# Ordering of engine accesses to the shared PSUM banks for the attention outputs, the scores and the first square-sum statistic

A Trainium2 kernel in raw Bass, reviewed for correctness before it was run.

## The reference

~~~python
import jax, jax.numpy as jnp
from jax import lax
import numpy as np
D_MODEL = 1024
BATCH = 1
SEQ = 256
DEPTH = 2
HEAD_DIM = 64
N_HEADS = D_MODEL // HEAD_DIM
N_HEADS_MOBA = N_HEADS // 2
N_HEADS_DIL = N_HEADS - N_HEADS_MOBA
D_MOBA = N_HEADS_MOBA * HEAD_DIM
D_DIL = N_HEADS_DIL * HEAD_DIM
D_FF = 4 * D_MODEL
MOBA_BLOCK = 256
MOBA_TOPK = 3
MOBA_Q_BLOCK = 32
DILATED_CONFIGS = ((128, 1), (512, 4), (2048, 16))
DIL_Q_BLOCK = 64
ROPE_THETA = 10000.0
NORM_EPS = 1e-6
NEG_INF = -1e30
kernel_name = "hymba_moba_dilated_hybrid"
def rms_norm(x, g):
    xf = x.astype(jnp.float32)
    y = xf * lax.rsqrt(jnp.mean(xf * xf, axis=-1, keepdims=True) + NORM_EPS)
    return (y * g.astype(jnp.float32)).astype(x.dtype)
def rope_tables(seq):
    inv = 1.0 / (ROPE_THETA ** (jnp.arange(0, HEAD_DIM, 2, dtype=jnp.float32) / HEAD_DIM))
    ang = jnp.arange(seq, dtype=jnp.float32)[:, None] * inv[None, :]
    return jnp.cos(ang), jnp.sin(ang)
def apply_rope(x, cos, sin):
    x1, x2 = jnp.split(x.astype(jnp.float32), 2, axis=-1)
    out = jnp.concatenate([x1 * cos - x2 * sin, x2 * cos + x1 * sin], axis=-1)
    return out.astype(x.dtype)
def split_heads(t, n_heads):
    b, s, _ = t.shape
    return t.reshape(b, s, n_heads, HEAD_DIM).transpose(0, 2, 1, 3)
def merge_heads(t):
    b, h, s, hd = t.shape
    return t.transpose(0, 2, 1, 3).reshape(b, s, h * hd)
def moba_attention(q, k, v):
    b, h, s, hd = q.shape
    nb = -(-s // MOBA_BLOCK)
    pad = nb * MOBA_BLOCK - s
    k_blocks = jnp.pad(k, ((0, 0), (0, 0), (0, pad), (0, 0))).reshape(b, h, nb, MOBA_BLOCK, hd)
    v_blocks = jnp.pad(v, ((0, 0), (0, 0), (0, pad), (0, 0))).reshape(b, h, nb, MOBA_BLOCK, hd)
    k_mean = jnp.mean(k_blocks.astype(jnp.float32), axis=3)
    q_block_id = jnp.arange(s) // MOBA_BLOCK
    gate = jnp.einsum('bhsd,bhnd->bhsn', q.astype(jnp.float32), k_mean)
    past = jnp.arange(nb)[None, :] < q_block_id[:, None]
    gate = jnp.where(past, gate, NEG_INF)
    topk = min(MOBA_TOPK, nb)
    _, sel = lax.top_k(gate, topk)
    sel_valid = sel < q_block_id[:, None]
    gather_blocks = jax.vmap(jax.vmap(lambda blocks, idx: blocks[idx]))
    scale = HEAD_DIM ** -0.5
    def one_block(start):
        qb = lax.dynamic_slice_in_dim(q, start, MOBA_Q_BLOCK, axis=2)
        selb = lax.dynamic_slice_in_dim(sel, start, MOBA_Q_BLOCK, axis=2)
        validb = lax.dynamic_slice_in_dim(sel_valid, start, MOBA_Q_BLOCK, axis=2)
        t = start + jnp.arange(MOBA_Q_BLOCK)
        own = start // MOBA_BLOCK
        k_own = lax.dynamic_index_in_dim(k_blocks, own, axis=2, keepdims=False)
        v_own = lax.dynamic_index_in_dim(v_blocks, own, axis=2, keepdims=False)
        k_sel = gather_blocks(k_blocks, selb)
        v_sel = gather_blocks(v_blocks, selb)
        s_sel = jnp.einsum('bhqd,bhqkjd->bhqkj', qb, k_sel).astype(jnp.float32) * scale
        s_sel = jnp.where(validb[..., None], s_sel, NEG_INF).reshape(b, h, MOBA_Q_BLOCK, topk * MOBA_BLOCK)
        s_own = jnp.einsum('bhqd,bhjd->bhqj', qb, k_own).astype(jnp.float32) * scale
        own_pos = own * MOBA_BLOCK + jnp.arange(MOBA_BLOCK)
        s_own = jnp.where(own_pos[None, :] <= t[:, None], s_own, NEG_INF)
        p = jax.nn.softmax(jnp.concatenate([s_sel, s_own], axis=-1), axis=-1).astype(v.dtype)
        p_sel = p[..., :topk * MOBA_BLOCK].reshape(b, h, MOBA_Q_BLOCK, topk, MOBA_BLOCK)
        p_own = p[..., topk * MOBA_BLOCK:]
        return (jnp.einsum('bhqkj,bhqkjd->bhqd', p_sel, v_sel)
                + jnp.einsum('bhqj,bhjd->bhqd', p_own, v_own))
    starts = jnp.arange(s // MOBA_Q_BLOCK) * MOBA_Q_BLOCK
    out = lax.map(one_block, starts)
    return jnp.moveaxis(out, 0, 2).reshape(b, h, s, hd)
def dilated_attention(q, k, v):
    b, h, s, hd = q.shape
    scale = HEAD_DIM ** -0.5
    def one_block(start):
        qb = lax.dynamic_slice_in_dim(q, start, DIL_Q_BLOCK, axis=2)
        t = start + jnp.arange(DIL_Q_BLOCK)
        outs, lses = [], []
        for window, dilation in DILATED_CONFIGS:
            n_keys = window // dilation + 1
            idx = t[:, None] - dilation * jnp.arange(n_keys)[None, :]
            valid = idx >= 0
            idx = jnp.maximum(idx, 0)
            kg = jnp.take(k, idx, axis=2)
            vg = jnp.take(v, idx, axis=2)
            sc = jnp.einsum('bhqd,bhqnd->bhqn', qb, kg).astype(jnp.float32) * scale
            sc = jnp.where(valid, sc, NEG_INF)
            lse = jax.nn.logsumexp(sc, axis=-1)
            p = jnp.exp(sc - lse[..., None])
            outs.append(jnp.einsum('bhqn,bhqnd->bhqd', p, vg.astype(jnp.float32)))
            lses.append(lse)
        w = jax.nn.softmax(jnp.stack(lses, axis=0), axis=0)
        out = jnp.einsum('gbhq,gbhqd->bhqd', w, jnp.stack(outs, axis=0))
        return out.astype(v.dtype)
    starts = jnp.arange(s // DIL_Q_BLOCK) * DIL_Q_BLOCK
    out = lax.map(one_block, starts)
    return jnp.moveaxis(out, 0, 2).reshape(b, h, s, hd)
def hybrid_layer(x, attn_norm, w_in, moba_out_norm, dil_out_norm, w_out,
                 mlp_norm, w_up, w_down, cos, sin):
    h = rms_norm(x, attn_norm)
    proj = h @ w_in
    qa, ka, va, qd, kd, vd = jnp.split(
        proj, [D_MOBA, 2 * D_MOBA, 3 * D_MOBA, 3 * D_MOBA + D_DIL, 3 * D_MOBA + 2 * D_DIL], axis=-1)
    qa = apply_rope(split_heads(qa, N_HEADS_MOBA), cos, sin)
    ka = apply_rope(split_heads(ka, N_HEADS_MOBA), cos, sin)
    va = split_heads(va, N_HEADS_MOBA)
    qd = apply_rope(split_heads(qd, N_HEADS_DIL), cos, sin)
    kd = apply_rope(split_heads(kd, N_HEADS_DIL), cos, sin)
    vd = split_heads(vd, N_HEADS_DIL)
    out_a = rms_norm(merge_heads(moba_attention(qa, ka, va)), moba_out_norm)
    out_d = rms_norm(merge_heads(dilated_attention(qd, kd, vd)), dil_out_norm)
    x = x + jnp.concatenate([out_a, out_d], axis=-1) @ w_out
    h = rms_norm(x, mlp_norm)
    x = x + jnp.square(jax.nn.relu(h @ w_up)) @ w_down
    return x
def setup_inputs(seed: int = 0) -> dict:
    key = jax.random.key(seed)
    ks = jax.random.split(key, 10)
    f32 = jnp.float32
    return {
        "x": jax.random.normal(ks[0], (BATCH, SEQ, D_MODEL), f32),
        "attn_norm": 1.0 + 0.02 * jax.random.normal(ks[1], (DEPTH, D_MODEL), f32),
        "w_in": jax.random.normal(ks[2], (DEPTH, D_MODEL, 3 * D_MODEL), f32) * D_MODEL ** -0.5,
        "moba_out_norm": 1.0 + 0.02 * jax.random.normal(ks[3], (DEPTH, D_MOBA), f32),
        "dil_out_norm": 1.0 + 0.02 * jax.random.normal(ks[4], (DEPTH, D_DIL), f32),
        "w_out": jax.random.normal(ks[5], (DEPTH, D_MODEL, D_MODEL), f32) * (2 * D_MODEL) ** -0.5,
        "mlp_norm": 1.0 + 0.02 * jax.random.normal(ks[6], (DEPTH, D_MODEL), f32),
        "w_up": jax.random.normal(ks[7], (DEPTH, D_MODEL, D_FF), f32) * D_MODEL ** -0.5,
        "w_down": jax.random.normal(ks[8], (DEPTH, D_FF, D_MODEL), f32) * D_FF ** -0.5,
        "final_norm": 1.0 + 0.02 * jax.random.normal(ks[9], (D_MODEL,), f32),
    }
def reference(x, attn_norm, w_in, moba_out_norm, dil_out_norm, w_out,
              mlp_norm, w_up, w_down, final_norm):
    cos, sin = rope_tables(x.shape[1])
    for l in range(DEPTH):
        x = hybrid_layer(x, attn_norm[l], w_in[l], moba_out_norm[l], dil_out_norm[l], w_out[l],
                         mlp_norm[l], w_up[l], w_down[l], cos, sin)
    return rms_norm(x, final_norm)
_drawn_inputs = setup_inputs
def setup_inputs(seed=0):
    import zlib
    import numpy as np
    out = dict(_drawn_inputs(seed))
    spreads = {}
    factors = {}
    for name, (base, spread) in spreads.items():
        noise = np.random.default_rng([zlib.crc32(name.encode()), seed]).standard_normal(out[name].shape)
        drawn = base * np.exp(spread * noise) if base else spread * noise
        out[name] = __import__('jax').numpy.asarray(drawn.astype(out[name].dtype))
    for name, factor in factors.items():
        out[name] = (out[name] * factor).astype(out[name].dtype)
    return out
~~~

## The kernel before

This version failed with a data race:

~~~text
PsumBankConflict: PSUM bank conflict (core 0): DVE READ(psum) and the earlier Activation READ(psum) both use PSUM bank 7, partitions 0-31, and nothing orders them: the earlier instruction is Activation instruction #54 and engine DVE is only synchronized with Activation instructions through #53. Two engines may not access one 2048-byte PSUM bank within the same 32-partition quadrant at the same time, reads included and whether or not their bytes overlap (here partitions 0-127 on Activation and 0-127 on DVE): the bank is one single-ported RAM per partition and the hardware does not arbitrate. On trn2 the NEFF runs to completion and NRT reports TRAINIUM_NC_ERROR_TYPE_PSUM_COLLISION (NRT_EXEC_COMPLETED_WITH_ERR, code 1004), a colliding read can return corrupted data and a colliding Activation or DVE write is mostly dropped; measured for every pairing of a PE write, an Activation read or write and a DVE read or write in one block, clean across quadrants and across banks. Order the two with a semaphore wait, or put them on different banks. (neuron-cc's scheduler fences such pairs, in a pass concourse does not run; Tile serializes the accesses to each PSUM bank.)
Prior Instruction I-591 : ACT Activation out=[dt.float32@o_sq_set:[[512, 128], [1, 256]]] in=[dt.float32@psum_set+3584:[[4096, 128], [1, 256]], 0, 1, 0] func=ActivationFunctionType.Square  update:S[o_squared]++1
[cut]
~~~

Parts that the change does not touch are left out, as marked.

~~~python
import math
import numpy as np
import concourse.bass as bass
from concourse import mybir
from contextlib import ExitStack
F32 = mybir.dt.float32
F32R = mybir.dt.float32r
BF16 = mybir.dt.bfloat16
ALU = mybir.AluOpType
ACT = mybir.ActivationFunctionType
P = 128
D_MODEL = 1024
SEQ = 256
DEPTH = 2
HEAD_DIM = 64
HALF = HEAD_DIM // 2
N_HEADS = D_MODEL // HEAD_DIM
SET_HEADS = N_HEADS // 2
D_SET = SET_HEADS * HEAD_DIM
D_FF = 4 * D_MODEL
SCALE = HEAD_DIM ** -0.5
DILATED_CONFIGS = ((128, 1), (512, 4), (2048, 16))
ROPE_THETA = 10000.0
NORM_EPS = 1e-6
NEG_INF = -1e30
TOK = SEQ // P
KT = D_MODEL // P
BANK = 512
CHUNK = 2048
UNIT = CHUNK // 2
RING = 4
UNITS_HELD = 2 * RING
GROUPS = 3 * D_MODEL // BANK
IN_CHUNKS = 2 * GROUPS
OUT_CHUNKS = D_MODEL * D_MODEL // (P * CHUNK)
ATT_UNITS = 2 * (IN_CHUNKS + OUT_CHUNKS)
UPS = D_FF // BANK * 2
CHUNKS = IN_CHUNKS + OUT_CHUNKS + 2 * UPS
UNITS = 2 * CHUNKS
FIRST_UP = IN_CHUNKS + OUT_CHUNKS
WARM_UP = 8
HI_AHEAD = 6
LO_AHEAD = 4
VISITS = CHUNKS // RING
MLP_TURNS = (UPS - 2) // 2
SPLIT_TURNS = MLP_TURNS - 1
GROUP_COLUMNS = [3, 4, 5, 0, 1, 2]
ROPE_GROUPS = {0: 0, 1: 1, 3: 2, 4: 3}
V_GROUPS = {2: 0, 5: 1}
QK_AT = {23 + 2 * h if h < 8 else 38 + h: h for h in range(N_HEADS)}
NORM_AT = {s + 1: h for s, h in QK_AT.items()}
PT_AT = {s + 3: h for s, h in QK_AT.items()}
PV_AT = {s + 4: h // 2 for s, h in QK_AT.items() if h % 2 == 1}
EVICT_AT = {s + 1: p for s, p in PV_AT.items()}
QKT_AT = {12: 0, 13: 1, 20: 2, 21: 3, 37: 4, 39: 5, 44: 6, 47: 7}
ROPE_AT = {8 * g + 8: g for g in ROPE_GROUPS}
V_AT = {8 * g + 8: g for g in V_GROUPS}
TAIL = 56
STAT_D = 44
X_AT = {TAIL + n: n for n in range(2 * TOK)}
PAIRS = N_HEADS // 2
SET_PAIRS = PAIRS // 2
SET_ADDS = SET_PAIRS - 1
TR_X, TR_M, TRS = 0, KT, 2 * KT
ST_X, ST_D, ST_A, ST_M, STATS = 0, 1, 2, 3, 4
def hybrid_kernel(nc, x_d, w_in, w_out, w_up, w_down, final_g, gain_rows_d, ident_d, masks_d, rope_d,
                  out_d):
    ctx = ExitStack()
    with ctx:
        def sb(name, shape, dt=F32):
            return ctx.enter_context(nc.sbuf_tensor(name, [P, *shape], dt))
        def sem(name):
            return ctx.enter_context(nc.semaphore(name))
# ... lines 74 to 77 left out
        xt = sb("xt", [KT, 2, SEQ], F32R)
        ot_hi = sb("ot_hi", [KT, SEQ], F32R)
        ot_lo = sb("ot_lo", [KT, SEQ], F32R)
        squares = sb("squares", [TOK, D_MODEL], BF16)
# ... lines 82 to 93 left out
        up_sq = sb("up_sq", [2, SEQ])
        h_hi = ot_hi[:, 0:4, :].rearrange("p (b j) t -> p b j t", b=2)
        h_lo = ot_lo[:, 0:4, :].rearrange("p (b j) t -> p b j t", b=2)
        masks = sb("masks", [2, 2 * P])
# ... lines 98 to 103 left out
        gain_rows = ctx.enter_context(nc.sbuf_tensor("gain_rows", [n_gains, P], F32))
        gains_all = sb("gains_all", [n_gains + layer_gains])
        gains = sb("gains", [layer_gains])
        row_bias = sb("row_bias", [2, TOK])
        row_sum = sb("row_sum", [TOK, N_HEADS])
        row_inv = sb("row_inv", [TOK, N_HEADS])
        sums = sb("sums", [STATS, TOK])
        means = sb("means", [STATS, TOK])
        rstd = sb("rstd", [STATS, TOK])
        powers = sb("powers", [2, TOK])
        ones = sb("ones", [1])
        psum = ctx.enter_context(nc.psum_tensor("psum", [P, 8, BANK], F32))
# ... lines 116 to 144 left out
        summed = sem("summed")
        mean_done = sem("mean_done")
        rstd_done = sem("rstd_done")
        rope_scaled = sem("rope_scaled")
# ... lines 149 to 154 left out
        scored = sem("scored")
        masked = sem("masked")
        exp_done = sem("exp_done")
        inv_done = sem("inv_done")
# ... lines 159 to 161 left out
        pv_done = sem("pv_done")
        o_hi_done = sem("o_hi_done")
        o_split = sem("o_split")
        o_squared = sem("o_squared")
        o_sums_added = sem("o_sums_added")
        o_summed = sem("o_summed")
# ... lines 168 to 186 left out
        def turned_tile(x_or_m, k):
            return x_or_m[k % 4][:, k // 4 * SEQ:(k // 4 + 1) * SEQ]
        def o_tile(p):
            return o_bank[:, p % 2 * SEQ:(p % 2 + 1) * SEQ]
        def o_gain(p):
            column = p + (2 * KT + SET_PAIRS if p < SET_PAIRS else 2 * KT - SET_PAIRS)
            return gains[:, column:column + 1]
# ... lines 194 to 265 left out
        def _(pool):
            pool.memset(powers[:, 0, :], -0.5).then_inc(powers_set, 1)
            pool.memset(powers[:, 1, :], -1.0).then_inc(powers_set, 1)
            pool.memset(ones[:, :], 1.0).then_inc(powers_set, 1)
            def inverse_rms(l, n, width=D_MODEL):
                if n in (ST_X, ST_M):
                    wait_all(pool, (powers_set, 3), (summed, l * 2 + int(n == ST_M) + 2))
                    pool.tensor_scalar(means[:, n, :], sums[:, n, :], 1.0 / width, NORM_EPS,
                                       ALU.mult, ALU.add).then_inc(mean_done, 1)
                pool.wait_ge(mean_done, l * STATS + n + 1)
                pool.tensor_tensor(rstd[:, n, :], means[:, n, :], powers[:, int(n == ST_M), :],
                                   ALU.pow).then_inc(rstd_done, 1)
            def rope_sum(l, j, t):
                pool.wait_ge(rope_terms, l * 8 + 2 * j + t + 1)
                if t == 0:
                    pool.wait_ge(qk_turned, l * 8 + 2 * j + 2)
                pool.tensor_tensor(roped[:, j % 2, t, :], rope_a[:, t, :], rope_b[:, t, :], ALU.add)\
                    .then_inc(rope_done, 1)
            def add_squares(l, p):
                st, n = divmod(p, SET_PAIRS)
                pool.wait_ge(o_squared, l * PAIRS + p + 1)
                before = (l * 2 + st) * SET_ADDS + n - 1
                if before > 0:
                    pool.wait_ge(o_sums_added, before)
                if n == 1 and before > 0:
                    pool.wait_ge(o_summed, l * 2 + st)
                pool.tensor_tensor(o_sum[:, :], o_sq[:, 0, :] if n == 1 else o_sum[:, :], o_sq[:, n % 2, :],
                                   ALU.add).then_inc(o_sums_added, 1)
            for l in range(DEPTH):
                pool.wait_ge(hi_done, l * UNITS + 1)
                pool.tensor_tensor(w_lo[:, 0, BANK:UNIT], raw[:, 0, BANK:UNIT], w_hi[:, 0, BANK:UNIT].bitcast(F32),
                                   ALU.subtract).then_inc(first_lo_half, 1)
                inverse_rms(l, ST_X)
                for j in range(3):
                    for t in range(TOK):
                        rope_sum(l, j, t)
                add_squares(l, 1)
                add_squares(l, 2)
                for t in range(TOK):
                    rope_sum(l, 3, t)
                add_squares(l, 3)
                inverse_rms(l, ST_D)
                for p in range(SET_PAIRS + 1, PAIRS):
                    add_squares(l, p)
                inverse_rms(l, ST_A)
                inverse_rms(l, ST_M)
            for t in range(TOK):
                pool.wait_ge(mean_done, DEPTH * STATS + t + 1)
                pool.tensor_tensor(rstd[:, ST_X, t:t + 1], means[:, ST_X, t:t + 1], powers[:, 0, t:t + 1],
                                   ALU.pow).then_inc(rstd_done, 1)
        @block.scalar
        def _(act):
            act.dma_start(raw[:, 0, 0:BANK], w_in[0, 0:P, GROUP_COLUMNS[0] * BANK:(GROUP_COLUMNS[0] + 1) * BANK])\
                .then_inc(first_ready[0], 16)
            act.dma_start(gain_rows[:, :], gain_rows_d).then_inc(gains_loaded, 16)
            act.wait_ge(powers_set, 3)
            act.activation(squares[:, 0, 0:TOK], powers[:, 0, :], ACT.Copy).then_inc(summed, 1)
            act.sem_inc(qk_copied, 1)
            act.sem_inc(p_copied, 1)
            act.sem_inc(exp_done, 2)
            def hi(l, c, slot, half, seen=None):
                if seen is not None:
                    act.wait_ge(raw_ready[slot], seen)
                act.wait_ge(weights_used, l * UNITS + c * 2 + (half + 1))
                part = slice(half * UNIT, (half + 1) * UNIT)
                act.copy(w_hi[:, slot, part], raw[:, slot, part]).then_inc(hi_done, 1)
            def turned_to_hi(l, n, tile, dst, gain):
                act.wait_ge(turned, l * TRS + n + 1)
                if n == TR_X:
                    act.wait_ge(gains_done, l + 1)
                act.activation(dst, tile, ACT.Copy, scale=gains[:, gain:gain + 1]).then_inc(turned_hi, 1)
            def o_to_hi(l, p):
                act.wait_ge(pv_done, l * N_HEADS + 2 * p + 4)
                act.activation(ot_hi[:, p, :], o_tile(p), ACT.Copy, scale=o_gain(p)).then_inc(o_hi_done, 1)
                added = (l * 2 + p // SET_PAIRS) * SET_ADDS + (p % SET_PAIRS // 2)
                if added > 0:
                    act.wait_ge(o_sums_added, added)
                act.activation(o_sq[:, p % 2, :], o_tile(p), ACT.Square).then_inc(o_squared, 1)
            def square_sums(l, n):
                act.wait_ge(summed, l * 2 + int(n == ST_M) + 1)
                for t in range(TOK):
                    last = act.activation(squares[:, t, :], x[:, t, :], ACT.Square,
                                          accum_out=sums[:, n, t:t + 1])
                last.then_inc(summed, 1)
            for l in range(DEPTH):
                def x_to_hi(l, k):
                    turned_to_hi(l, TR_X + k, turned_tile(x_banks, k), xt[:, k, 0, :], k)
                act.wait_ge(weights_used, l * UNITS + 1)
                act.wait_ge(first_ready[0], l * 16 + 16)
                act.copy(w_hi[:, 0, 0:BANK], raw[:, 0, 0:BANK]).then_inc(first_hi, 1)
                if l == 0:
                    x_to_hi(l, 0)
                act.wait_ge(first_ready[1], l * 16 + 16)
                act.copy(w_hi[:, 0, BANK:UNIT], raw[:, 0, BANK:UNIT]).then_inc(hi_done, 1)
                for k in range(1 if l == 0 else 0, 4):
                    x_to_hi(l, k)
                for u in range(1, HI_AHEAD):
                    hi(l, u // 2, u // 2 % RING, u % 2, visit(l, u // 2))
                    if u == (1 if l == 0 else 2):
                        for k in range(4, KT):
                            x_to_hi(l, k)
                square_sums(l, ST_X)
                for s in range(2 * ATT_UNITS):
                    u = s // 2 + HI_AHEAD
                    if s in V_AT:
                        g = V_AT[s]
                        act.wait_ge(weights_used, used(l, 4 * g + 3))
                        act.wait_ge(rstd_done, l * STATS + ST_X + 1)
                        for t in range(TOK):
                            last = act.activation(v[:, V_GROUPS[g], t, :], banks[2 * (g % 2) + t][:, :],
                                                  ACT.Copy, scale=rstd[:, ST_X, t:t + 1])
                        last.then_inc(v_done, 1)
                    if s in QKT_AT:
                        n = QKT_AT[s]
                        dst = (q_t, k_t)[n // 2 % 2]
                        act.wait_ge(qk_turned, l * 8 + n + 5)
                        act.copy(dst[:, 2 * (n % 2):2 * (n % 2) + 2, :],
                                 t_bank[:, :].rearrange("p (a b) -> p a b", a=2)).then_inc(qk_copied, 1)
                    if s in PT_AT:
                        h = PT_AT[s]
                        act.wait_ge(p_turned, l * N_HEADS + h + 5)
                        act.wait_ge(pv_done, l * N_HEADS + h + 1)
                        act.copy(probs_t[:, h % 2, :], t_bank[:, 0:3 * P]).then_inc(p_copied, 1)
                    if s in QK_AT:
                        h = QK_AT[s]
                        act.wait_ge(masked, l * N_HEADS + h + 1)
                        act.wait_ge(p_turned, l * N_HEADS + h + 1)
                        for t in range(TOK):
                            cols = slice(0, P) if t == 0 else slice(P, 3 * P)
                            last = act.activation(probs[:, h % 4, cols], scores[:, h % 2, cols], ACT.Exp,
                                                  scale=-1.0, bias=row_bias[:, h % 2, t:t + 1],
                                                  accum_out=row_sum[:, t, h:h + 1])
                        last.then_inc(exp_done, 1)
                    if s in EVICT_AT:
                        o_to_hi(l, EVICT_AT[s])
                    if s % 2 == 0 and u < 2 * (FIRST_UP + 2):
                        hi(l, u // 2, u // 2 % RING, u % 2, visit(l, u // 2))
                for k in range(KT):
                    turned_to_hi(l, TR_M + k, turned_tile(m_banks, k), xt[:, k, 0, :], KT + k)
                square_sums(l, ST_M)
                def h_to_hi(l, i, b, c_up):
                    act.wait_ge(weights_used, used(l, c_up * 2 + 1))
                    act.copy(up_cross[:, :, :], up_banks[b][:, :, SEQ:2 * SEQ]).then_inc(cross_copied, 1)
                    act.wait_ge(h_done, l * UPS + i + 1)
                    act.wait_ge(weights_used, used(l, i * 4 + (2 * (FIRST_UP - 2) + 1)))
                    act.copy(h_hi[:, b, :, :], up_sq[:, :, :]).then_inc(h_hi_done, 1)
                def hi_chunk(l, c, slot, seen):
                    for half in range(2):
                        hi(l, c, slot, half, seen if half == 0 else None)
# ... lines 415 to 429 left out
            for t in range(TOK):
                for n in range(2):
                    act.wait_ge(x_updated, 2 * TOK * DEPTH + 2 * t + n + 1)
                    act.wait_ge(summed, DEPTH * 2 + 2 * t + n + 1)
                    act.activation(squares[:, t, n * BANK:(n + 1) * BANK],
                                   x[:, t, n * BANK:(n + 1) * BANK], ACT.Square,
                                   scale=D_MODEL ** -0.5, accum_out=sums[:, n, t:t + 1]).then_inc(summed, 1)
            for t in range(TOK):
                act.wait_ge(rstd_done, DEPTH * STATS + t + 1)
                act.wait_ge(x_gained, t + 1)
                act.activation(x[:, t, BANK:D_MODEL], rope_a[:, t, :], ACT.Copy,
                               scale=rstd[:, ST_X, t:t + 1]).then_inc(final_by_act, 1)
            act.wait_ge(final_by_act, 2)
            act.dma_start(out_d[0][P:SEQ, BANK:D_MODEL], x[:, 1, BANK:D_MODEL]).then_inc(out_written, 16)
        @block.vector
        def _(dve):
# ... lines 446 to 459 left out
            def o_to_lo(l, p):
                dve.wait_ge(o_hi_done, l * PAIRS + p + 1)
                dve.scalar_tensor_tensor(out=ot_lo[:, p, :], in0=o_tile(p), scalar=o_gain(p),
                                         in1=ot_hi[:, p, :].bitcast(F32), op0=ALU.mult, op1=ALU.subtract)\
                    .then_inc(o_split, 1)
            def o_mean(l, n, stat):
                dve.wait_ge(o_summed, l * 2 + int(n == ST_A) + 1)
                dve.tensor_scalar(means[:, n, :], stat, 1.0 / D_SET, NORM_EPS, ALU.mult, ALU.add)\
                    .then_inc(mean_done, 1)
            def norm(l, h):
                dve.wait_ge(exp_done, l * N_HEADS + h + 3)
                dve.reciprocal(row_inv[:, :, h:h + 1], row_sum[:, :, h:h + 1]).then_inc(inv_done, 1)
                dve.wait_ge(inv_done, l * N_HEADS + h + 1)
                for t in range(TOK):
                    part = probs[:, h % 4, 0:P] if t == 0 else probs[:, h % 4, P:3 * P]
# ... lines 475 to 480 left out
            def scale_rope(l):
                wait_all(dve, (rope_loaded, 16), (rstd_done, l * STATS + ST_X + 1))
                for t in range(TOK):
                    last = dve.tensor_scalar(rope_r[:, t, :], rope_tab[:, t, :],
                                             rstd[:, ST_X, t:t + 1], None, ALU.mult)
                last.then_inc(rope_scaled, 1)
            def rope_products(l, g, t):
# ... lines 488 to 497 left out
                dve.tensor_tensor(rope_a[:, t, :].rearrange("p (a c) -> p a c", c=HALF), halves,
                                  wide(cos, 2 * SET_HEADS), ALU.mult)
                b = rope_b[:, t, :].rearrange("p (a c) -> p a c", c=HALF)
                dve.tensor_tensor(b[:, 0::2, :], halves[:, 1::2, :], wide(neg, SET_HEADS), ALU.mult)
                dve.tensor_tensor(b[:, 1::2, :], halves[:, 0::2, :], wide(sin, SET_HEADS), ALU.mult)\
                    .then_inc(rope_terms, 1)
            def first_lo(l):
# ... lines 505 to 513 left out
            for l in range(DEPTH):
# ... lines 515 to 527 left out
                for s in range(2 * ATT_UNITS):
                    u = s // 2 + LO_AHEAD
                    if s in QK_AT:
                        h = QK_AT[s]
                        m = masks[:, h // SET_HEADS, :]
                        wait_all(dve, (masks_loaded, 16), (scored, l * N_HEADS + h + 1),
                                 (exp_done, l * N_HEADS + h + 1))
                        bank = s_banks[h % 2]
                        dve.tensor_tensor_reduce(out=scores[:, h % 2, 0:P], in0=bank[:, 0:P], in1=m[:, P:2 * P],
                                                 scale=-SCALE, scalar=3.0e38, op0=ALU.add, op1=ALU.min,
                                                 accum_out=row_bias[:, h % 2, 0:1])
                        dve.tensor_tensor_reduce(out=scores[:, h % 2, P:3 * P], in0=bank[:, P:3 * P], in1=m,
                                                 scale=-SCALE, scalar=3.0e38, op0=ALU.add, op1=ALU.min,
                                                 accum_out=row_bias[:, h % 2, 1:2]).then_inc(masked, 1)
                    if s in NORM_AT:
                        norm(l, NORM_AT[s])
# ... lines 544 to 550 left out
                    if s == STAT_D + 1:
                        o_mean(l, ST_D, stat_d)
                    if s in X_AT:
                        n, t = divmod(X_AT[s], TOK)
                        if X_AT[s] == 0:
                            dve.wait_ge(weights_used, used(l, 2 * IN_CHUNKS + 3))
                            dve.wait_ge(rstd_done, l * STATS + ST_D + 1)
                        add_to_x(acc_d[t][n], t, n, ST_D, x_d_added)
                    if s % 2 == 1 and u < 2 * FIRST_UP + 1:
                        lo(l, u // 2, u // 2 % RING, u % 2)
                o_mean(l, ST_A, stat_a)
                dve.wait_ge(rstd_done, l * STATS + ST_A + 1)
                dve.wait_ge(x_d_added, l * 4 + 4)
                for n in range(2):
# ... lines 565 to 613 left out
                if l + 1 < DEPTH:
                    first_lo(l + 1)
                dve.wait_ge(rstd_done, l * STATS + ST_M + 1)
                if l + 1 < DEPTH:
                    for n in range(2):
# ... lines 619 to 633 left out
            def final_mean(t):
                dve.wait_ge(summed, DEPTH * 2 + 2 * t + 3)
                dve.scalar_tensor_tensor(out=means[:, ST_X, t:t + 1], in0=sums[:, 0, t:t + 1], scalar=NORM_EPS,
                                         in1=sums[:, 1, t:t + 1], op0=ALU.add, op1=ALU.add)\
                    .then_inc(mean_done, 1)
            def gain_only(t):
                dve.wait_ge(x_updated, 2 * TOK * DEPTH + 2 * t + 2)
                dve.tensor_tensor(rope_a[:, t, :], x[:, t, BANK:D_MODEL], final_gain[:, BANK:D_MODEL], ALU.mult)\
                    .then_inc(x_gained, 1)
            def gain_and_norm(t):
                dve.wait_ge(rstd_done, DEPTH * STATS + t + 1)
                dve.scalar_tensor_tensor(out=x[:, t, 0:BANK], in0=x[:, t, 0:BANK], scalar=rstd[:, ST_X, t:t + 1],
                                         in1=final_gain[:, 0:BANK], op0=ALU.mult, op1=ALU.mult)\
# ... lines 647 to 659 left out
        def _(pe):
            pe.sem_inc(weights_used, UNITS_HELD)
            pe.sem_inc(qk_turned, 4)
            pe.sem_inc(p_turned, 4)
            pe.sem_inc(pv_done, 2)
            pe.wait_ge(ones_set, 1)
            pe.wait_ge(powers_set, 3)
            def warm_up(n):
                for _ in range(n):
                    pe.matmul(banks[1][:, :], squares[:, 1, 0:P], squares[:, 1, 0:BANK], start=True, stop=True)
            warm_up(8)
            pe.wait_ge(gains_loaded, 32)
            pe.transpose(banks[0][:, 0:n_gains], gain_rows[:, :], ident[0:n_gains, 0:n_gains])\
                .then_inc(gains_turned, 1)
            pe.wait_ge(gains_kept, 1)
            def unit_ready(l, c, half):
                pe.wait_ge(split_done, l * UNITS + c * 2 + (half + 1 + UNITS_HELD))
            def three(out, s_hi, s_lo, m_hi, m_lo, first, last):
                pe.matmul(out, s_hi, m_hi, start=first, stop=False)
                pe.matmul(out, s_hi, m_lo, start=False, stop=False)
                return pe.matmul(out, s_lo, m_hi, start=False, stop=last)
            def turn(out, src, k):
                for t in range(TOK):
                    last = pe.transpose(out[:, t * P:(t + 1) * P], src[:, t, k * P:(k + 1) * P], ident[:, :])
                return last
            def turn_x(tiles, ks):
                for k in ks:
                    turn(turned_tile(tiles, k), x, k).then_inc(turned, 1)
            def project_in(l, s):
                u = s // 2
                g, k = u // 4, u % 4 * 2 + s % 2
                c = u // 2
                cols = slice((k % 4) * BANK, (k % 4 + 1) * BANK)
                if s == 1:
                    pe.wait_ge(first_lo_half, l + 1)
                elif s % 2 == 0:
                    unit_ready(l, c, u % 2)
                if g == 0:
                    pe.wait_ge(turned_lo, l * TRS + TR_X + k + 1)
                if k == 0 and g in (2, 3, 5):
                    pe.wait_ge(rope_terms, l * 8 + 2 * ROPE_GROUPS[g - 2] + 2)
                if k == 0 and g == 4:
                    pe.wait_ge(v_done, l * 2 + 1)
                for t in range(TOK):
                    tok = slice(t * P, (t + 1) * P)
                    last = three(banks[2 * (g % 2) + t][:, :], xt[:, k, 0, tok], xt[:, k, 1, tok],
                                 w_hi[:, c % RING, cols], w_lo[:, c % RING, cols], k == 0, k == KT - 1)
                    if t == TOK - 1 and s % 2 == 1:
                        last.then_inc(weights_used, 1)
            def project_out(l, acc, k, u, t, n, first, last):
                c = u // 2
                cols = slice((u % 2) * UNIT + n * BANK, (u % 2) * UNIT + (n + 1) * BANK)
                tok = slice(t * P, (t + 1) * P)
                return three(acc[t][n][:, :], ot_hi[:, k, tok], ot_lo[:, k, tok],
                             w_hi[:, c % RING, cols], w_lo[:, c % RING, cols], first, last)
            def attention(l, s):
                if s in QKT_AT:
                    n = QKT_AT[s]
                    j = n // 2
                    pe.wait_ge(rope_done, l * 8 + 2 * j + 2)
                    pe.wait_ge(qk_copied, l * 8 + n + 1)
                    pe.wait_ge(p_copied, l * N_HEADS + sum(x_ < s for x_ in PT_AT) + 1)
                    for k in range(2):
                        for t in range(TOK):
                            f = 2 * (n % 2) + k
                            last = pe.transpose(t_bank[:, k * SEQ + t * P:k * SEQ + (t + 1) * P],
                                                roped[:, j % 2, t, f * P:(f + 1) * P], ident[:, :])
                    last.then_inc(qk_turned, 1)
                if s in PV_AT:
                    p = PV_AT[s]
                    st = p // SET_PAIRS
                    pe.wait_ge(p_copied, l * N_HEADS + 2 * p + 3)
                    pe.wait_ge(v_done, l * 2 + st + 1)
                    if p >= 2:
                        pe.wait_ge(o_squared, l * PAIRS + p - 1)
                        pe.wait_ge(o_split, l * PAIRS + p - 1)
                    rows = [slice(e * HEAD_DIM, (e + 1) * HEAD_DIM) for e in range(2)]
                    heads = [slice((2 * p + e) % SET_HEADS * HEAD_DIM, ((2 * p + e) % SET_HEADS + 1) * HEAD_DIM)
                             for e in range(2)]
                    for e in range(2):
                        pe.matmul(o_tile(p)[rows[e], :], v[:, st, 0, heads[e]], probs_t[:, e, 0:SEQ],
                                  start=True, stop=False)
                    for e in range(2):
                        pe.matmul(o_tile(p)[rows[e], P:SEQ], v[:, st, 1, heads[e]], probs_t[:, e, SEQ:3 * P],
                                  start=False, stop=True).then_inc(pv_done, 1)
                if s in PT_AT:
                    h = PT_AT[s]
                    pe.wait_ge(normed, l * N_HEADS + h + 1)
                    pe.wait_ge(p_copied, l * N_HEADS + h + 1)
                    pe.wait_ge(qk_copied, l * 8 + sum(x_ <= s for x_ in QKT_AT) + 1)
                    for n in range(3):
                        last = pe.transpose(t_bank[:, n * P:(n + 1) * P], probs[:, h % 4, n * P:(n + 1) * P],
                                            ident[:, :])
                    last.then_inc(p_turned, 1)
                if s in QK_AT and QK_AT[s] % 2 == 0:
                    h = QK_AT[s]
                    hh = h % SET_HEADS
                    if hh % 4 == 0:
                        pe.wait_ge(qk_copied, l * 8 + 4 * (h // SET_HEADS) + hh // 4 + 4)
                    if h >= 2:
                        pe.wait_ge(masked, l * N_HEADS + h)
                    lower, upper = slice(0, HEAD_DIM), slice(HEAD_DIM, P)
                    n = hh // 2
                    pe.matmul(s_banks[0][:, 0:P], q_t[lower, n, 0:P], k_t[lower, n, 0:P],
                              start=True, stop=True)
                    pe.matmul(s_banks[1][:, 0:P], q_t[upper, n, 0:P], k_t[upper, n, 0:P],
                              start=True, stop=True)
                    pe.matmul(s_banks[0][:, P:3 * P], q_t[lower, n, P:2 * P], k_t[lower, n, :],
                              start=True, stop=True).then_inc(scored, 1)
                    pe.matmul(s_banks[1][:, P:3 * P], q_t[upper, n, P:2 * P], k_t[upper, n, :],
                              start=True, stop=True).then_inc(scored, 1)
                if s == STAT_D:
                    sum_squares(l, 0, stat_d)
            def sum_squares(l, st, stat):
                pe.wait_ge(o_sums_added, (l * 2 + st + 1) * SET_ADDS)
                for t in range(TOK):
                    last = pe.matmul(stat[:, t:t + 1], o_sum[:, t * P:(t + 1) * P], ones[:, :],
                                     start=True, stop=True)
                last.then_inc(o_summed, 1)
            def up_row(l, c, slot, b, k):
                if k % 4 == 0:
                    unit_ready(l, c, k // 4)
                cols = [slice(k * SEQ + f * P, k * SEQ + (f + 1) * P) for f in range(2)]
                for f in range(2):
                    pe.matmul(up_banks[b][:, f, :], w_hi[:, slot, cols[f]],
                              xt[:, k, :, :].rearrange("p a b -> p (a b)"), start=k == 0, stop=False)
                for f in range(2):
                    last = pe.matmul(up_banks[b][:, f, SEQ:2 * SEQ], w_lo[:, slot, cols[f]], xt[:, k, 0, :],
                                     start=False, stop=k == KT - 1)
                if k % 4 == 3:
                    last.then_inc(weights_used, 1)
            def up(l, c, slot, b):
                for k in range(KT):
                    up_row(l, c, slot, b, k)
            def down(l, i, c, slot, b, first=False, last=False):
                pe.wait_ge(h_split, l * UPS + i + 1)
                if last:
                    unit_ready(l, c, 1)
                    for step in range(2 * TOK):
                        n, t = divmod(step, TOK) if l + 1 < DEPTH else (step % 2, step // 2)
                        if step == 2 * TOK - 1 and l + 1 < DEPTH:
                            pe.wait_ge(x_updated, l * 4 + 6)
                            turn_x(x_banks, range(4))
                        for j in range(2):
                            cols = slice(j * UNIT + n * BANK, j * UNIT + (n + 1) * BANK)
                            tok = slice(t * P, (t + 1) * P)
                            mm = three(acc_d[t][n][:, :], h_hi[:, b, j, tok], h_lo[:, b, j, tok],
                                       w_hi[:, slot, cols], w_lo[:, slot, cols], False, j == 1)
                        if step < 2 * TOK - 1:
                            mm.then_inc(acc_mlp_done, 1)
                    mm.then_inc(weights_used, 2)
                    return
                for j in range(2):
                    unit_ready(l, c, j)
                    for t in range(TOK):
                        for n in range(2):
                            cols = slice(j * UNIT + n * BANK, j * UNIT + (n + 1) * BANK)
                            tok = slice(t * P, (t + 1) * P)
                            mm = three(acc_d[t][n][:, :], h_hi[:, b, j, tok], h_lo[:, b, j, tok],
                                       w_hi[:, slot, cols], w_lo[:, slot, cols], first and j == 0, False)
                    mm.then_inc(weights_used, 1)
            for l in range(DEPTH):
                for s in range(4 * IN_CHUNKS):
                    if s == 0 and l == 0:
                        for n in range(2):
                            pe.wait_ge(x_loaded[n], 16)
                            turn_x(x_banks, range(2 * n, 2 * n + 2))
                    if s == 2:
                        pe.wait_ge(x_loaded[2], 16)
                        pe.wait_ge(x_updated, l * 4 + 4)
                        pe.wait_ge(turned_lo, l * TRS + TR_X + 4)
                        turn_x(x_banks, range(4, KT))
                    project_in(l, s)
                    attention(l, s)
                pe.wait_ge(rope_terms, l * 8 + 8)
                for u in range(2 * IN_CHUNKS, 2 * IN_CHUNKS + 4, 2):
                    k0 = u - 2 * IN_CHUNKS
                    for t in range(TOK):
                        for k in range(k0, k0 + 2):
                            if t == 0:
                                unit_ready(l, u // 2, k - k0)
                                pe.wait_ge(o_split, l * PAIRS + k + 1)
                            elif k == 0:
                                pe.wait_ge(v_done, l * 2 + 2)
                            for n in range(2):
# ... lines 845 to 848 left out
                u0 = 2 * IN_CHUNKS + 4
                pe.wait_ge(masked, l * N_HEADS + N_HEADS)
                for k in range(3):
                    unit_ready(l, (u0 + k) // 2, k % 2)
                    pe.wait_ge(o_split, l * PAIRS + SET_PAIRS + k + 1)
                    for n in range(2):
                        project_out(l, acc_a, 4 + k, u0 + k, 0, n, k == 0, False)
                    attention(l, TAIL + k)
                pe.wait_ge(p_copied, l * N_HEADS + N_HEADS + 1)
                for k in range(3):
                    project_out(l, acc_a, 4 + k, u0 + k, 1, 0, k == 0, False)
                unit_ready(l, u0 // 2 + 1, 1)
                pe.wait_ge(o_split, l * PAIRS + PAIRS)
                sum_squares(l, 1, stat_a)
                for t, n in ((0, 0), (1, 0), (0, 1)):
                    project_out(l, acc_a, 7, u0 + 3, t, n, False, True).then_inc(acc_a_done, 1)
                pe.wait_ge(mean_done, l * STATS + ST_A + 1)
                for k in range(4):
                    if k == 2:
# ... lines 868 to 898 left out
_INS = ["x", "w_in", "w_out", "w_up", "w_down", "final_norm"]
def kernel(**inputs):
# ... lines 901 to 910 left out
    args = [nc.dram_tensor(n, a.shape, _mybir.dt.from_np(a.dtype), kind="ExternalInput").ap()
            for n, a in arrays.items()]
    args.append(nc.dram_tensor("out", (1, SEQ, D_MODEL), _mybir.dt.float32, kind="ExternalOutput").ap())
# ... lines 914 to 917 left out
~~~

## The change

The change makes TensorE, ScalarE and VectorE take turns on the PSUM bank that holds both attention-output tiles, instead of treating its two halves as independent buffers. ScalarE squares an output tile first and then makes the scaled copy, so the one semaphore `o_hi_done` releases VectorE after both reads. TensorE starts the next pair's product only when VectorE has finished the previous pair's split. The square-sum statistic of the first head set is likewise fenced from the score matmuls and the mask reads on either side of it.

~~~diff
--- before.py
+++ after.py
@@ -335,13 +335,13 @@
                     act.wait_ge(gains_done, l + 1)
                 act.activation(dst, tile, ACT.Copy, scale=gains[:, gain:gain + 1]).then_inc(turned_hi, 1)
             def o_to_hi(l, p):
                 act.wait_ge(pv_done, l * N_HEADS + 2 * p + 4)
-                act.activation(ot_hi[:, p, :], o_tile(p), ACT.Copy, scale=o_gain(p)).then_inc(o_hi_done, 1)
                 added = (l * 2 + p // SET_PAIRS) * SET_ADDS + (p % SET_PAIRS // 2)
                 if added > 0:
                     act.wait_ge(o_sums_added, added)
                 act.activation(o_sq[:, p % 2, :], o_tile(p), ACT.Square).then_inc(o_squared, 1)
+                act.activation(ot_hi[:, p, :], o_tile(p), ACT.Copy, scale=o_gain(p)).then_inc(o_hi_done, 1)
             def square_sums(l, n):
                 act.wait_ge(summed, l * 2 + int(n == ST_M) + 1)
                 for t in range(TOK):
                     last = act.activation(squares[:, t, :], x[:, t, :], ACT.Square,
@@ -729,11 +729,10 @@
                     p = PV_AT[s]
                     st = p // SET_PAIRS
                     pe.wait_ge(p_copied, l * N_HEADS + 2 * p + 3)
                     pe.wait_ge(v_done, l * 2 + st + 1)
-                    if p >= 2:
-                        pe.wait_ge(o_squared, l * PAIRS + p - 1)
-                        pe.wait_ge(o_split, l * PAIRS + p - 1)
+                    if p > 0:
+                        pe.wait_ge(o_split, l * PAIRS + p)
                     rows = [slice(e * HEAD_DIM, (e + 1) * HEAD_DIM) for e in range(2)]
                     heads = [slice((2 * p + e) % SET_HEADS * HEAD_DIM, ((2 * p + e) % SET_HEADS + 1) * HEAD_DIM)
                              for e in range(2)]
                     for e in range(2):
@@ -755,9 +754,11 @@
                     h = QK_AT[s]
                     hh = h % SET_HEADS
                     if hh % 4 == 0:
                         pe.wait_ge(qk_copied, l * 8 + 4 * (h // SET_HEADS) + hh // 4 + 4)
-                    if h >= 2:
+                    if h == SET_HEADS:
+                        pe.wait_ge(mean_done, l * STATS + ST_D + 1)
+                    elif h >= 2:
                         pe.wait_ge(masked, l * N_HEADS + h)
                     lower, upper = slice(0, HEAD_DIM), slice(HEAD_DIM, P)
                     n = hh // 2
                     pe.matmul(s_banks[0][:, 0:P], q_t[lower, n, 0:P], k_t[lower, n, 0:P],
@@ -768,8 +769,9 @@
                               start=True, stop=True).then_inc(scored, 1)
                     pe.matmul(s_banks[1][:, P:3 * P], q_t[upper, n, P:2 * P], k_t[upper, n, :],
                               start=True, stop=True).then_inc(scored, 1)
                 if s == STAT_D:
+                    pe.wait_ge(masked, l * N_HEADS + SET_HEADS)
                     sum_squares(l, 0, stat_d)
             def sum_squares(l, st, stat):
                 pe.wait_ge(o_sums_added, (l * 2 + st + 1) * SET_ADDS)
                 for t in range(TOK):
~~~

## The check

The check is the build for the chip, then a run in the instruction-level simulator with its race detector on. The run must end, and the outputs must be finite and agree with the reference within bounds. The ways it can end:

A. it passes
B. a data race: two accesses to the same memory (SBUF, PSUM or DRAM) that nothing orders, a PSUM bank conflict among them
C. a semaphore race: a wait that different increments can meet, or an increment or clear that is not ordered with a wait and can change what the wait sees
D. deadlock or hang: instructions wait on each other for ever, whether the build finds the cycle, the simulator stops, or the run times out
E. NaN or inf turns up in an output or on the way
F. wrong values: finite, but they differ from the reference by more than the check allows
G. a read of memory that was never written or still holds another tile's data, or an access out of bounds
H. the build refuses the kernel: no space, an operand or instruction that the hardware rules do not allow, or a check of the builder such as low-precision accumulation
I. the chip stops the program with an error

## The review, before the run

**Output bank (bank 7), highest risk.** The Trainium skill's PSUM page forbids two engines in one bank and quadrant at once, reads and disjoint columns included. Both `o_tile` halves are in this bank.
- ACT against DVE on pair p: Square is issued first, and the later Copy carries `o_hi_done`. `o_to_lo` waits for `l * PAIRS + p + 1`. ACT is FIFO, so this covers both reads.
- PE against both: PV p waits `o_split >= l * PAIRS + p`, so DVE has finished p-1. DVE had waited on the Copy, which follows the Square. Dropping the `o_squared` wait loses nothing.
- ACT on p+1 against DVE on p: ACT waits `pv_done`, PE waited `o_split`, so the two are ordered transitively.
- p = 0 of layer 1: PE already waited `o_split >= l * PAIRS + PAIRS` in layer 0's tail. `stat_a` follows that same wait, and `mean_done` for ST_A precedes the next writes.

**Score banks and `stat_d`.** The location is not shown. The score tiles use 384 of 512 columns, and the new fences fit a `stat_d` in the spare columns.
- Before the write at step 44, `masked >= l*16+8` covers DVE's reads through head 7.
- After it, head 8 at step 46 waits `mean_done >= l*4+2`, set by DVE at step 45. The `masked` wait that head 8 loses was already made by PE at step 44.
- `mean_done` counts X=1, D=2, A=3, M=4 per layer. Pool's X increment precedes DVE's D through `rstd_done` and `scale_rope`, so the threshold has one meaning.

**Deadlock from tighter waits.** PV steps are 29, 33, 37, 41, 51, 53, 55, 57; ACT evictions come one step later. DVE's call of `o_to_lo` is not shown; the same step is assumed.
- PE 53 needs o_split 5, from DVE 52 and ACT 52. ACT 52 needs `p_turned` and the head-14 scores, both from PE 52, and mask 14 from DVE 52. None needs PE 53.
- PE 55 needs DVE 54 and ACT 54, which need PE 53 and 54. PE 57 needs DVE 56 and ACT 56, which need PE 55 and 56.
- The Copy now also waits `o_sums_added`: thresholds 0,0,1,1,3,3,4,4 in layer 0. Pair 2 needs Pool's first addition, after ACT 34. Pair 4 needs the third, after ACT 42 and rope sum 3 (DVE 40). Pair 6 needs the fourth: `o_squared` 6 from ACT 54, plus `o_summed` 1 and the ST_D mean, both long past. Layer 1 begins at 6, all from layer 0.
- PE 44 needs masks from DVE 37 and additions from ACT 42. DVE 45 needs PE 44, and PE 46 needs DVE 45. There is no cycle.

**Other checks found safe.**
- `o_sq`: pair 2 overwrites slot 0 and pair 3 slot 1, both after addition 1; pair 4 waits for three additions.
- `t_bank`: only PE writes and ACT reads; `qk_copied` and `p_copied` order every reuse.
- Projection banks: `rope_terms` and `v_done` guard reuse two groups later.
- `x_banks`: tiles k and k+4 share a bank, and PE waits `turned_lo ... + 4` before tiles 4–7.
- PV accumulation: `start=True` clears the written bits of its own quadrants; the other half is finished and never accumulates again.
- Numerics, shapes and dtypes: the two activations only change places.

**Least trust.** The hidden `m_banks` code deserves the least. `turned_tile` pairs k with k+4 there too, so PE must hold tiles 4–7 until DVE has finished 0–3. The previous run stopped at the output bank, so it does not vouch for later code. The up-projection banks carry a smaller doubt: ACT reads one half and DVE presumably the other, which is safe if DVE first waits `cross_copied`. The visible `x_banks` wait suggests the bank rule was respected there.

Chances: A 79%, B 11%, C 2%, D 4%, E 0.5%, F 2%, G 0.5%, H 0.5%, I 0.5%.

Forecast: A.

## The result

The version passed the check.

## Why

The earlier run decides the central point. Its message names an Activation Square that reads `psum_set+3584` and updates `o_squared`. Since 3584 = 7 × 512, this is the first tile of bank 7, an even pair. DVE was ordered only through Activation #53.

In the old `o_to_hi`, the activation before the Square is the Copy that increments `o_hi_done`, and `o_to_lo` waits on `o_hi_done`. The DVE line is cut from the message, but this reading fits all of it: DVE was released after the first of ACT's two reads.

**ACT and DVE on one pair.** The Square now comes first, and the Copy after it carries `.then_inc(o_hi_done, 1)`. One wait in `o_to_lo`, `l * PAIRS + p + 1`, therefore covers both reads. Keeping the old order and its increments without a second DVE wait would keep the reported conflict.

**PE against both readers.** The two halves of `o_bank` lie in the same bank, and PV writes all 128 partitions. The old wait for `p - 1` splits did not itself keep PE from writing pair p while pair p-1 was still being read. `pe.wait_ge(o_split, l * PAIRS + p)` requires pairs 0 to p-1 to be finished. A split follows the Copy, which follows the Square, so the `o_squared` wait is no longer needed. The same wait orders ACT on pair p+1 after DVE on pair p, through `pv_done`. With the old wait, a conflict of PE with ACT would be expected for pairs 5 to 7, where ACT evicts pair p-1 after the last `p_copied` increment that PV p waits for; for earlier pairs that eviction comes first. The version with only the activations swapped was not run.

**Layer change.** For p = 0 no `o_split` wait is made. In layer 1, PE has already passed `pe.wait_ge(o_split, l * PAIRS + PAIRS)` and the ST_A `mean_done` wait in layer 0's tail.

**First statistic.** At step 44 PE waits for `masked` of heads 0 to 7. DVE reads `stat_d` at step 45 in `o_mean`, and head 8 at step 46 waits `mean_done >= l * STATS + 2`. Pool's ST_X increment comes before DVE's ST_D increment, so a count of 2 means that the read is done. A threshold one lower would already be met by ST_X and would order nothing. The place of `stat_d` is in lines left out; the fences make sense if it shares a bank with the scores.

**No cycle.** The tightest stretch is PV at steps 53, 55 and 57. Each PV needs the eviction at the step before it, and that eviction needs PE work of that step or earlier. The Copy now also waits on `o_sums_added`, with thresholds 0, 0, 1, 1, 3, 3, 4, 4 in layer 0. Each needs squares of earlier pairs only. For pair 4 the third addition also needs rope sum 3, whose products DVE makes at step 40, before ACT's step 52.

**Not settled.** The pass covers the whole version. Which of the three fences is necessary on its own was not run, and the step at which DVE calls `o_to_lo` is in lines left out.

## On a chip

The pass shows that the simulator's detector found no unordered pair of accesses and that values agreed within bounds; a chip run was not made. The Trainium skill's PSUM page says that collisions are not arbitrated and that accumulation bits persist from earlier kernels. By the code, each PV pair starts with `start=True`, so stale bits should not matter there; the timing and precision of the float32r products on silicon rest on nothing shown.

## The review in hindsight

The forecast of A was right. The step that decided it was treating bank 7 as one resource and checking each engine pair on it: ACT with DVE through the Copy that now comes last, PE through `o_split >= l * PAIRS + p`, and ACT on the next pair through PE. It also saw that the dropped `o_squared` wait is implied, and that head 8 loses a `masked` wait which PE had already made at step 44.

The deadlock trace was the other necessary half, because the change makes PE wait for a nearer pair and puts the Copy behind Pool's additions. The thresholds and steps it worked out agree with the printed code.

The 11% left for a race went mainly to `m_banks`, whose surrounding code is left out. The run reported nothing there. Keeping that doubt open was reasonable, since the earlier run had stopped before it could vouch for later banks.

## What to carry to other kernels

When two buffers share a PSUM bank on the same 32-partition quadrant, order every engine's accesses there, reads and disjoint columns included, as the Trainium skill's PSUM page requires. If one engine reads a tile twice and another engine is released by a semaphore, put the increment on the last read; the earlier run failed where it sat on the first. After a wait is tightened, trace the steps again for a cycle, and check that a shared counter's threshold can be met only by the increments meant.
